# A change to a kernel

A Trainium2 kernel in Tile. Each change is traced through the code before it is run; then its result is given, and at the end why.

## The inputs

From the reference program:

~~~python
D_MODEL = 1024
BATCH = 1
SEQ = 2048
DEPTH = 1
MIX_WIDTH = D_MODEL
SB_WIDTH = D_MODEL // 2
SB_HEADS = 8
SB_HEAD_DIM = SB_WIDTH // SB_HEADS
POOL_WIDTH = MIX_WIDTH - SB_WIDTH
POOL_WINDOWS = (2, 4, 8, 16)
POOL_GROUPS = len(POOL_WINDOWS)
POOL_GROUP_DIM = POOL_WIDTH // POOL_GROUPS
IN_WIDTH = 3 * SB_WIDTH + POOL_WIDTH
D_FF = -(-8 * D_MODEL // (3 * 256)) * 256
Q_BLOCK = 128
N_MOD = 6
EPS = 1e-6
kernel_name = "hybrid_stickbreak_pool_block"
_drawn_inputs = setup_inputs
def setup_inputs(seed: int = 0) -> dict:
    key = jax.random.key(seed)
    ks = jax.random.split(key, 16)
    f32 = jnp.float32
    def nrm(k, shape, fan_in):
        return jax.random.normal(k, shape, f32) * fan_in ** -0.5
    def gain(k):
        return 1.0 + 0.05 * jax.random.normal(k, (DEPTH, D_MODEL), f32)
    return {
        "x": jax.random.normal(ks[0], (BATCH, SEQ, D_MODEL), f32),
        "c": jax.random.normal(ks[1], (BATCH, D_MODEL), f32),
        "w_cond": nrm(ks[2], (DEPTH, D_MODEL, N_MOD * D_MODEL), D_MODEL),
        "b_cond": 0.01 * jax.random.normal(ks[3], (DEPTH, N_MOD * D_MODEL), f32),
        "g_mix_pre": gain(ks[4]),
        "g_mix_post": gain(ks[5]),
        "w_in": nrm(ks[6], (DEPTH, D_MODEL, IN_WIDTH), D_MODEL),
        "w_pool": nrm(ks[7], (DEPTH, POOL_GROUPS, POOL_GROUP_DIM, POOL_GROUP_DIM), POOL_GROUP_DIM),
        "pool_scale": 1.0 + 0.1 * jax.random.normal(ks[8], (DEPTH, POOL_WIDTH), f32),
        "w_out": nrm(ks[9], (DEPTH, MIX_WIDTH, D_MODEL), MIX_WIDTH),
        "g_ffn_pre": gain(ks[10]),
        "g_ffn_post": gain(ks[11]),
        "w_gate": nrm(ks[12], (DEPTH, D_MODEL, D_FF), D_MODEL),
        "w_up": nrm(ks[13], (DEPTH, D_MODEL, D_FF), D_MODEL),
        "w_down": nrm(ks[14], (DEPTH, D_FF, D_MODEL), D_FF),
    }
def setup_inputs(seed=0):
    import zlib
    import numpy as np
    out = dict(_drawn_inputs(seed))
    spreads = {}
    factors = {'b_cond': 3.724}
    for name, (base, spread) in spreads.items():
        noise = np.random.default_rng([zlib.crc32(name.encode()), seed]).standard_normal(out[name].shape)
        drawn = base * np.exp(spread * noise) if base else spread * noise
        out[name] = __import__('jax').numpy.asarray(drawn.astype(out[name].dtype))
    for name, factor in factors.items():
        out[name] = (out[name] * factor).astype(out[name].dtype)
    return out
~~~

## The kernel

This version passes the check below.

~~~python
from contextlib import ExitStack
import concourse.bass as bass
import concourse.tile as tile
from concourse import mybir
from concourse.masks import make_identity
from concourse._compat import with_exitstack
F32 = mybir.dt.float32
F32R = mybir.dt.float32r
AF = mybir.ActivationFunctionType
ALU = mybir.AluOpType
ET = mybir.EngineType
PSUM = bass.MemoryType.PSUM
DRAM = bass.MemoryType.DRAM
P = 128
S = 2048
D = 1024
KC = D // P
HEADS = 8
DH = 64
SBW = 512
NG = 4
DFF = 2816
NF = DFF // P
TB = 512
NTB = S // TB
NT = S // P
EPS = 1e-6
NEG = -1e30
YGAP = 2
WT = 4
LAG = 2
OFF = 7
@with_exitstack
def block_kernel(ctx, tc, x, c, w_cond, b_cond, g_mix_pre, g_mix_post, w_in, w_pool,
                 pool_scale, w_out, g_ffn_pre, g_ffn_post, w_gate, w_up, w_down, out):
    nc = tc.nc
    CS, WS, WOS = nc.gpsimd, nc.gpsimd, 4
    xf = x[0]
    of = out[0]
    w_cond, w_in, w_out = w_cond[0], w_in[0], w_out[0]
    w_gate, w_up, w_down = w_gate[0], w_up[0], w_down[0]
    w_pool = w_pool[0]
    def raw(ap):
        return ap.bitcast(F32)
    def split(hi, lo, src, low=nc.vector):
        nc.scalar.copy(hi, src)
        low.tensor_tensor(lo, src, raw(hi), ALU.subtract)
    def rows(w):
        return w.rearrange("(kc p) n -> p kc n", p=P)
    def mm3(ps, terms, first=True, last=True):
        n = len(terms)
        for i, ((lh, ll), (rh, rl)) in enumerate(terms):
            nc.tensor.matmul(ps, lh, rh, start=first and i == 0, stop=False)
            nc.tensor.matmul(ps, lh, rl, start=False, stop=False)
            nc.tensor.matmul(ps, ll, rh, start=False, stop=last and i == n - 1)
    def open_pool(stack, name, bufs=1, side=None):
        kw = {"side": side} if side else {}
        return stack.enter_context(tc.tile_pool(name=name, bufs=bufs, reuse_waits="tile", **kw))
    dram = ctx.enter_context(tc.tile_pool(name="dram", bufs=1, space=DRAM))
    const = ctx.enter_context(tc.tile_pool(name="const", bufs=1))
    def dt(name, shape):
        return dram.tile(shape, F32, tag=name, name=name)
    qd = [[dt(f"qd{i}_{tb}", [2, P, TB]) for tb in range(NTB)] for i in range(4)]
    kd = [[dt(f"kd{i}_{tb}", [2, P, TB]) for tb in range(NTB)] for i in range(4)]
    vd = [dt(f"vd{i}", [TB, HEADS, P]) for i in range(NTB)]
    mtd = [dt(f"mtd{i}", [KC, P, TB]) for i in range(NTB)]
    x1d = [dt(f"x1d{i}", [P, D]) for i in range(NT)]
    h2d = [dt(f"h2d{i}", [P, KC, P]) for i in range(NT // 2)]
    f0d = [dt(f"f0d{i}", [P, TB]) for i in range(NT // 2)]
    gmd = dt("gmd", [P, D])
    gfd = dt("gfd", [P, D])
    ident = const.tile([P, P], F32, tag="ident", name="ident")
    make_identity(nc, ident)
    mhalf = const.tile([P, 1], F32, tag="mhalf", name="mhalf")
    nc.vector.memset(mhalf, -0.5)
    mods = {n: const.tile([P, KC], F32, tag=n, name=n) for n in ("am", "bm", "af", "bf")}
    def rstd_of(pool, ss, name):
        v = pool.tile([P, 1], F32, tag="rs_v", bufs=2, name=f"{name}_v")
        nc.vector.tensor_scalar(v, ss, 1.0 / D, EPS, ALU.mult, ALU.add)
        r = pool.tile([P, 1], F32, tag="rs_r", bufs=2, name=f"{name}_r")
        nc.gpsimd.tensor_tensor(r, v, mhalf, ALU.pow)
        return r
    def modulated_t(pool, new_ps, xs, a, b, name):
        for half in range(2):
            pt = new_ps(f"{name}_pt{half}")
            for j in range(4):
                kc = 4 * half + j
                nc.tensor.transpose(pt[:, j * P:(j + 1) * P], xs[:, kc * P:(kc + 1) * P], ident)
            h32 = pool.tile([P, 4, P], F32, tag="h32", bufs=3, name=f"{name}_h{half}")
            for j in range(4):
                kc = 4 * half + j
                if half:
                    nc.scalar.activation(h32[:, j, :], pt[:, j * P:(j + 1) * P], AF.Identity,
                                         bias=b[:, kc:kc + 1], scale=a[:, kc:kc + 1])
                else:
                    nc.vector.tensor_scalar(h32[:, j, :], pt[:, j * P:(j + 1) * P],
                                            a[:, kc:kc + 1], b[:, kc:kc + 1], ALU.mult, ALU.add)
            yield slice(4 * half, 4 * half + 4), h32
    ph1 = ExitStack()
    order = ExitStack()
    order.enter_context(tc.manual_schedule(engines={ET.PE, ET.Activation, ET.DVE, ET.Pool}))
    psp = ph1.enter_context(tc.tile_pool(name="ps1", bufs=2, space=PSUM, reuse_waits="tile"))
    c1 = open_pool(ph1, "c1")
    wst = open_pool(ph1, "wst", bufs=2)
    up = open_pool(ph1, "up")
    def psum(tag, bufs, name):
        return psp.tile([P, TB], F32, tag=tag, bufs=bufs, name=name)
    mm_ps = lambda name: psum("mm", 2, name)
    z_ps = lambda name: psum("z", 2, name)
    t_ps = lambda name: psum("wt", 2, name)
    av_ps = lambda name: psum("av", 2, name)
    ident_r = c1.tile([P, P], F32R, tag="ident_r", name="ident_r")
    nc.vector.tensor_copy(ident_r, ident)
    ones = c1.tile([P, P], F32, tag="ones", name="ones")
    nc.vector.memset(ones, 1.0)
    neg32 = c1.tile([P, P], F32, tag="neg32", name="neg32")
    nc.gpsimd.memset(neg32, 0.0)
    nc.gpsimd.affine_select(out=neg32, in_=neg32, compare_op=ALU.is_gt, fill=NEG, base=0,
                            pattern=[[-1, P]], channel_multiplier=1)
    neg_r = c1.tile([P, P], F32R, tag="neg_r", name="neg_r")
    nc.vector.tensor_copy(neg_r, neg32)
    rcnt = c1.tile([P, 16], F32, tag="rcnt", name="rcnt")
    for j in range(16):
        nc.gpsimd.memset(rcnt[:, j:j + 1], 1.0 / (j + 1))
    colv = c1.tile([P, 68], F32, tag="colv", name="colv")
    cs = c1.tile([P, KC], F32, tag="cs", name="cs")
    wp = [(c1.tile([P, P], F32R, tag=f"wph{g}", name=f"wph{g}"),
           c1.tile([P, P], F32R, tag=f"wpl{g}", name=f"wpl{g}")) for g in range(NG)]
    halo = [c1.tile([P, 16], F32, tag=f"halo{g}", name=f"halo{g}") for g in range(NG)]
    hts = ExitStack()
    ha = open_pool(hts, "ha", side="right")
    hb = open_pool(hts, "hb", side="right")
    pro = ExitStack()
    hc = open_pool(pro, "hc", side="right")
    tokp = open_pool(pro, "tok", bufs=2, side="right")
    condst = ExitStack()
    cond = open_pool(condst, "cond", bufs=2, side="right")
    ht = {}
    lows = []
    c_sb = cond.tile([P, KC], F32, tag="c", bufs=1, name="c_sb")
    nc.sync.dma_start(c_sb, c[0].rearrange("(p kc) -> p kc", p=P))
    vrows = cond.tile([P, P], F32, tag="vrows", bufs=1, name="vrows")
    nc.sync.dma_start(vrows[0:48, :], b_cond[0].rearrange("(r q) -> r q", q=P))
    nc.sync.dma_start(vrows[48:56, :], g_mix_pre[0].rearrange("(r q) -> r q", q=P))
    nc.sync.dma_start(vrows[56:64, :], g_ffn_pre[0].rearrange("(r q) -> r q", q=P))
    nc.sync.dma_start(vrows[64:68, :], pool_scale[0].rearrange("(r q) -> r q", q=P))
    nc.scalar.activation(cs, c_sb, AF.Sigmoid)
    nc.vector.tensor_tensor(cs, cs, c_sb, ALU.mult)
    tv = t_ps("tv")
    nc.tensor.transpose(tv[:, 0:68], vrows[0:68, :], ident[0:68, 0:68])
    nc.vector.tensor_copy(colv, tv[:, 0:68])
    wc_rows = w_cond.rearrange("(p kc) n -> p kc n", p=P)
    def cond_step(acc, part, kc):
        wc = cond.tile([P, D], F32, tag="wc", bufs=4, name=f"wc{part}_{kc}")
        nc.sync.dma_start(wc, wc_rows[:, kc, part * D:(part + 1) * D])
        if kc == 0:
            nc.vector.tensor_scalar_mul(acc, wc, cs[:, 0:1])
        elif part > 1 and kc % 2:
            nc.scalar.mul(wc, wc, cs[:, kc:kc + 1])
            nc.gpsimd.tensor_tensor(acc, acc, wc, ALU.add)
        else:
            nc.vector.scalar_tensor_tensor(acc, wc, cs[:, kc:kc + 1], acc, ALU.mult, ALU.add)
    def new_acc(part):
        return cond.tile([P, D], F32, tag="acc", bufs=2, name=f"acc{part}")
    def column_part(acc, part, dst):
        ps = t_ps(f"cp{part}")
        for kc in range(KC):
            nc.tensor.matmul(ps[:, kc:kc + 1], acc[:, kc * P:(kc + 1) * P], ones[:, 0:1],
                             start=True, stop=True)
        nc.vector.tensor_tensor(dst, ps[:, 0:KC], colv[:, part * KC:(part + 1) * KC], ALU.add)
    def scale_part(acc, part, dst, g0):
        column_part(acc, part, dst)
        nc.vector.scalar_tensor_tensor(dst, dst, 1.0, colv[:, g0:g0 + KC], ALU.add, ALU.mult)
    def gate_part(acc, part, g_post, dst):
        g = cond.tile([1, D], F32, tag="grow", bufs=1, name=f"gr{part}")
        nc.sync.dma_start(g, g_post)
        b = cond.tile([1, D], F32, tag="brow", bufs=1, name=f"br{part}")
        nc.sync.dma_start(b, b_cond[:, part * D:(part + 1) * D])
        o = cond.tile([P, D], F32, tag="wc", bufs=4, name=f"go{part}")
        for half in range(2):
            cols = slice(half * TB, (half + 1) * TB)
            ps = z_ps(f"gp{part}_{half}")
            nc.tensor.matmul(ps, ones, acc[:, cols], start=True, stop=False)
            nc.tensor.matmul(ps, ones[0:1, :], b[0:1, cols], start=False, stop=True)
            pg = z_ps(f"gg{part}_{half}")
            nc.tensor.matmul(pg, ones[0:1, :], g[0:1, cols], start=True, stop=True)
            nc.scalar.copy(o[:, cols], ps)
            nc.vector.tensor_tensor(o[:, cols], o[:, cols], pg, ALU.mult)
        nc.sync.dma_start(dst, o)
    def rest_of_cond():
        for part in (2, 3, 4, 5):
            acc = new_acc(part)
            for kc in range(KC):
                yield lambda: cond_step(acc, part, kc)
            for _ in range(1):
                yield lambda: None
            if part == 2:
                yield lambda: gate_part(acc, part, g_mix_post, gmd)
            elif part == 3:
                yield lambda: column_part(acc, part, mods["bf"])
            elif part == 4:
                yield lambda: scale_part(acc, part, mods["af"], 56)
            else:
                yield lambda: gate_part(acc, part, g_ffn_post, gfd)
    def normed_rows(tb, j, xs=None):
        t0 = tb * TB + j * P
        xt = tokp.tile([P, D], F32, tag="xt", name=f"xt{tb}_{j}")
        nc.sync.dma_start(xt, xf[t0:t0 + P, :])
        if xs is None:
            xs = tokp.tile([P, D], F32, tag="xs", name=f"xs{tb}_{j}")
        ss = tokp.tile([P, 1], F32, tag="ss", name=f"ss{tb}_{j}")
        nc.scalar.activation(xs, xt, AF.Square, accum_out=ss)
        r = rstd_of(tokp, ss, f"x{tb}_{j}")
        nc.vector.tensor_scalar_mul(xs, xt, r)
        return xs
    def new_tokens(tb):
        pool = {0: ha, 1: hc, 2: hb, 3: ha}[tb]
        ht[tb] = (pool.tile([P, KC, TB], F32R, tag="hi", name=f"hth{tb}"),
                  pool.tile([P, KC, TB], F32R, tag="lo", name=f"htl{tb}"))
    def put_tokens(tb, j, xs):
        hi, lo = ht[tb]
        cols = slice(j * P, (j + 1) * P)
        for kcs, h32 in modulated_t(tokp, t_ps, xs, mods["am"], mods["bm"], f"x{tb}_{j}"):
            eng = nc.gpsimd if kcs.start == 0 else nc.vector
            def low(h=hi[:, kcs, cols], l=lo[:, kcs, cols], src=h32, eng=eng):
                nc.scalar.copy(h, src)
                eng.tensor_tensor(l, src, raw(h), ALU.subtract)
            lows.append(low)
            if len(lows) > 1:
                lows.pop(0)()
            yield
        if j == 3:
            lows.pop(0)()
    def token_ops(tb, normed=None):
        new_tokens(tb)
        for j in range(4):
            if normed is None:
                xs = normed_rows(tb, j)
                yield
            else:
                xs = normed[j]
            yield from put_tokens(tb, j, xs)
    def store_qk(tb, ps, dst, name):
        eh = wst.tile([P, TB], F32R, tag="eh", bufs=1, name=f"{name}_{tb}h")
        el = wst.tile([P, TB], F32R, tag="el", bufs=1, name=f"{name}_{tb}l")
        split(eh, el, ps)
        nc.sync.dma_start(dst[tb][0], raw(eh))
        nc.sync.dma_start(dst[tb][1], raw(el))
    def pool_ops(tb, ps, g):
        win = 2 << g
        u = up.tile([P, 16 + TB], F32, tag="u", name=f"u{g}_{tb}")
        def take():
            nc.scalar.copy(u[:, 16:], ps)
            nc.gpsimd.tensor_copy(u[:, 0:16], halo[g])
            nc.gpsimd.tensor_copy(halo[g], u[:, TB:TB + 16])
        yield take
        prev, step, ahead, n = u, 1, 1, 0
        while step < win:
            cur = up.tile([P, 16 + TB], F32, tag=f"us{n % 2}", name=f"us{g}_{tb}_{step}")
            yield lambda: nc.vector.tensor_tensor(cur[:, ahead:], prev[:, ahead:],
                                                  prev[:, ahead - step:16 + TB - step], ALU.add)
            prev, step, ahead, n = cur, 2 * step, ahead + 2 * step, n + 1
        m = up.tile([P, TB], F32, tag="um", name=f"um{g}_{tb}")
        def mean():
            nc.vector.scalar_tensor_tensor(m, prev[:, 16:], 1.0 / win, u[:, 16:], ALU.mult, ALU.subtract)
            if tb == 0:
                first = up.tile([P, 16], F32, tag="uf", name=f"uf{g}")
                nc.vector.tensor_tensor(first[:, 0:win], prev[:, 16:16 + win], rcnt[:, 0:win], ALU.mult)
                nc.vector.tensor_tensor(m[:, 0:win], first[:, 0:win], u[:, 16:16 + win], ALU.subtract)
        yield mean
        mh = up.tile([P, TB], F32R, tag="umh", name=f"umh{g}_{tb}")
        ml = up.tile([P, TB], F32R, tag="uml", name=f"uml{g}_{tb}")
        yield lambda: split(mh, ml, m)
        for _ in range(YGAP):
            yield lambda: None
        def finish():
            py = mm_ps(f"y{g}_{tb}")
            mm3(py, [(wp[g], (mh, ml))])
            y = up.tile([P, TB], F32, tag="um", name=f"uy{g}_{tb}")
            nc.vector.tensor_scalar_mul(y, py, colv[:, 64 + g:65 + g])
            nc.sync.dma_start(mtd[tb][4 + g], y)
        yield finish
    small, urgent = [], []
    def run_small():
        if urgent:
            urgent.pop(0)()
        elif small:
            op = next(small[0], None)
            if op is None:
                small.pop(0)
                run_small()
            else:
                op()
    base = {"q": 0, "k": SBW, "u": 3 * SBW}
    def chunk_load(chunk, th):
        kind, m = chunk
        nm = f"w{kind}{m}_{th}"
        w32 = wst.tile([P, KC, P], F32, tag="w32", name=f"{nm}_32")
        n0 = base[kind] + m * P
        nc.sync.dma_start(w32, rows(w_in)[:, :, n0:n0 + P])
        return (w32, wst.tile([P, KC, P], F32R, tag="wh", name=f"{nm}_h"),
                wst.tile([P, KC, P], F32R, tag="wl", name=f"{nm}_l"))
    def chunk_split(c, part):
        ks = slice(2 * part, 2 * part + 2)
        split(c[1][:, ks, :], c[2][:, ks, :], c[0][:, ks, :], nc.gpsimd)
    def pieces(th, chunks, tasks, loaded):
        loaded = dict(enumerate(loaded))
        for i, (n, tb) in enumerate(tasks):
            kind, m = chunks[n]
            hi, lo = ht[tb]
            nxt = tasks[i + 1][0] if i + 1 < len(tasks) else n
            if nxt != n and nxt not in loaded:
                loaded[nxt] = chunk_load(chunks[nxt], th)
                coming = loaded[nxt]
            else:
                coming = None
            w = loaded[n]
            ps = mm_ps(f"{kind}{m}_{tb}")
            for k in range(KC):
                mm3(ps, [((w[1][:, k, :], w[2][:, k, :]), (hi[:, k, :], lo[:, k, :]))],
                    first=k == 0, last=k == KC - 1)
                if coming and k % 2 == 0:
                    chunk_split(coming, k // 2)
                if k == KC - 1:
                    if kind == "u":
                        ops = pool_ops(tb, ps, m)
                        urgent.append(next(ops))
                        small.append(ops)
                    else:
                        urgent.append(lambda a=(tb, ps, (qd if kind == "q" else kd)[m], f"{kind}{m}"): store_qk(*a))
                run_small()
                yield
    def v_pieces(wvs, pool):
        for tb in range(NTB):
            hi, lo = ht[tb]
            for j in range(4):
                ps = mm_ps(f"v{tb}_{j}")
                cols = slice(j * P, (j + 1) * P)
                for k in range(KC):
                    mm3(ps, [((hi[:, k, cols], lo[:, k, cols]), (wvs[0][:, k, :], wvs[1][:, k, :]))],
                        first=k == 0, last=k == KC - 1)
                    if k == KC - 1:
                        urgent.append(lambda a=(tb, j, ps, pool): store_v(*a))
                    run_small()
                    yield
    def store_v(tb, j, ps, pool):
        ve = pool.tile([P, HEADS, 2, DH], F32R, tag="ve", bufs=1, name=f"ve{tb}_{j}")
        split(ve[:, :, 0, :], ve[:, :, 1, :], ps.rearrange("p (h d) -> p h d", d=DH))
        nc.sync.dma_start(vd[tb][j * P:(j + 1) * P], raw(ve.rearrange("p h l d -> p h (l d)")))
    def drain_small():
        while small or urgent:
            run_small()
    def weave(main, sides):
        for n, _ in enumerate(main):
            for ops, first, every in sides:
                if n >= first and (n - first) % every == 0:
                    next(ops, None)
        for ops, _, _ in sides:
            for _ in ops:
                pass
    def rest_of_cond_ops():
        for op in rest_of_cond():
            op()
            yield
    chunks = [("u", g) for g in range(NG)] + [(kind, hp) for hp in range(4) for kind in "qk"]
    early = [hb.tile([P, 4, D], F32, tag=tag, name=f"early_{tag}") for tag in ("hi", "lo")]
    for g in range(NG):
        nc.gpsimd.memset(halo[g], 0.0)
    new_tokens(0)
    ready = [normed_rows(0, j, early[0][:, j, :]) for j in range(4)]
    loaded = [chunk_load(chunks[0], 0)]
    acc0, acc1 = new_acc(0), new_acc(1)
    for kc in range(KC):
        cond_step(acc0, 0, kc)
        if kc % 2:
            chunk_split(loaded[0], kc // 2)
    column_part(acc0, 0, mods["bm"])
    for kc in range(KC):
        cond_step(acc1, 1, kc)
    scale_part(acc1, 1, mods["am"], 48)
    loaded.append(chunk_load(chunks[1], 0))
    ready1 = []
    for j in range(4):
        for _ in put_tokens(0, j, ready[j]):
            pass
        chunk_split(loaded[1], j)
        ready1.append(normed_rows(1, j, early[1][:, j, :]))
    for g in range(NG):
        w32 = cond.tile([P, P], F32, tag="wp32", name=f"wp32_{g}")
        nc.sync.dma_start(w32, w_pool[g])
        split(wp[g][0], wp[g][1], w32, nc.gpsimd)
    tasks = [(0, 0), (1, 0), (0, 1), (1, 1)] + [(n, tb) for n in range(2, len(chunks)) for tb in range(2)]
    token1 = token_ops(1, ready1)
    next(token1)
    wvs = []
    def v_weight_ops():
        condst.close()
        pool = open_pool(pro, "wv", bufs=2, side="right")
        wvs.extend((pool, pool.tile([P, KC, SBW], F32R, tag="wvh", bufs=1, name="wvh"),
                    pool.tile([P, KC, SBW], F32R, tag="wvl", bufs=1, name="wvl")))
        for j in range(4):
            cols = slice(j * P, (j + 1) * P)
            w32 = pool.tile([P, KC, P], F32, tag="wv32", bufs=1, name=f"wv32_{j}")
            nc.sync.dma_start(w32, rows(w_in)[:, :, 2 * SBW + j * P:2 * SBW + (j + 1) * P])
            yield
            for part in range(4):
                ks = slice(2 * part, 2 * part + 2)
                split(wvs[1][:, ks, cols], wvs[2][:, ks, cols], w32[:, ks, :])
                yield
    weave(pieces(0, chunks, tasks, loaded),
          [(token1, 0, 2), (rest_of_cond_ops(), 26, 3), (token_ops(2), 100, 6), (v_weight_ops(), 150, 2)])
    drain_small()
    weave(v_pieces(wvs[1:], wvs[0]), [(token_ops(3), 34, 4)])
    drain_small()
    pro.close()
    att = open_pool(ph1, "att", bufs=2)
    kv = {}
    def block_loads(h, tb):
        hp, j = h // 2, h % 2
        r = slice(j * DH, (j + 1) * DH)
        kt = att.tile([P, TB], F32R, tag="kt", bufs=6, name=f"kt{h}_{tb}")
        vt = att.tile([P, 4, P], F32R, tag="vt", bufs=6, name=f"vt{h}_{tb}")
        kv[h, tb] = kt, vt
        qt = att.tile([P, 2, TB], F32R, tag="qt", name=f"qt{h}_{tb}")
        for l in range(2):
            half = slice(l * DH, (l + 1) * DH)
            nc.sync.dma_start(raw(qt[half]), qd[hp][tb][:, r, :].rearrange("l d t -> d l t"))
            nc.sync.dma_start(raw(kt[half]), kd[hp][tb][l, r, :])
        nc.sync.dma_start(raw(vt), vd[tb][:, h, :].rearrange("(b p) e -> p b e", p=P))
        return qt
    qts, prevs, avs, wss = {}, {}, {}, {}
    def weights_step(u, i):
        h, tb, sc = u
        diag = sc == tb
        kt, qt = kv[h, sc][0], qts[h, tb]
        L = (i + 1) * P if diag else TB
        nm = f"{h}_{tb}_{sc}_{i}"
        z = z_ps(f"z{nm}")
        keys = kt[:, 0:L]
        nc.tensor.matmul(z[:, 0:L], qt[:, 0, i * P:(i + 1) * P], keys, start=True, stop=False)
        nc.tensor.matmul(z[:, 0:L], qt[:, 1, i * P:(i + 1) * P], keys, start=False, stop=not diag)
        if diag:
            nc.tensor.matmul(z[:, i * P:L], ident_r, neg_r, start=False, stop=True)
        sg = att.tile([P, TB], F32, tag="sg", bufs=5, name=f"sg{nm}")
        nc.scalar.activation(sg[:, 0:L], z[:, 0:L], AF.Sigmoid, scale=0.125)
        nc.scalar.activation(z[:, 0:L], z[:, 0:L], AF.Sigmoid, scale=-0.125)
        pr = att.tile([P, TB + 1], F32, tag="pr", bufs=6, name=f"pr{nm}")
        if diag:
            nc.vector.memset(pr[:, L:L + 1], 1.0)
        else:
            nc.vector.tensor_copy(pr[:, L:L + 1], prevs[i][:, 0:1])
        nc.vector.tensor_tensor_scan(pr[:, 0:L][:, ::-1], z[:, 0:L][:, ::-1], sg[:, 0:L],
                                     pr[:, L:L + 1], ALU.mult, ALU.bypass)
        w = att.tile([P, TB], F32, tag="w", bufs=OFF + 4, name=f"w{nm}")
        nc.gpsimd.tensor_tensor(w[:, 0:L], sg[:, 0:L], pr[:, 1:L + 1], ALU.mult)
        prevs[i] = pr
        wss.setdefault(u, []).append(w)
    def turn_step(u, b):
        h, tb, sc = u
        i0 = b if sc == tb else 0
        lo0 = i0 * P
        nm = f"{h}_{tb}_{sc}_{b}"
        wt = t_ps(f"wt{nm}")
        for i in range(i0, 4):
            nc.tensor.transpose(wt[:, i * P:(i + 1) * P], wss[u][i][:, b * P:(b + 1) * P], ident)
        wh = att.tile([P, TB], F32R, tag="wth", bufs=WT, name=f"wth{nm}")
        wl = att.tile([P, TB], F32R, tag="wtl", bufs=WT, name=f"wtl{nm}")
        split(wh[:, lo0:], wl[:, lo0:], wt[:, lo0:])
        return wh, wl, lo0
    def values_step(u, b, wh, wl, lo0):
        h, tb, sc = u
        hp, j = h // 2, h % 2
        first = sc == tb and b == 0
        last = sc == 0 and b == 3
        if first:
            avs[h, tb] = av_ps(f"av{h}_{tb}")
        av = avs[h, tb]
        vb = kv[h, sc][1][:, b, :]
        nc.tensor.matmul(av[:, lo0:], vb, wh[:, lo0:], start=first, stop=False)
        nc.tensor.matmul(av[:, lo0:], vb, wl[:, lo0:], start=False, stop=last)
        if last:
            o1 = att.tile([DH, TB], F32, tag="o1", bufs=1, name=f"o1_{h}_{tb}")
            nc.scalar.copy(o1, av[DH:P, :])
            nc.vector.tensor_tensor(o1, av[0:DH, :], o1, ALU.add)
            nc.sync.dma_start(mtd[tb][hp, j * DH:(j + 1) * DH, :], o1)
    def unit_loads(u):
        h, tb, sc = u
        if sc == tb:
            qts[h, tb] = block_loads(h, tb)
    chunks = []
    for hp in range(4):
        chunks += [("q", hp), ("k", hp)]
        chunks += [("u", g) for g in {1: (0, 1), 3: (2, 3)}.get(hp, ())]
    def fillers():
        first = chunk_load(chunks[0], 1)
        for part in range(4):
            chunk_split(first, part)
        yield from pieces(1, chunks, [(n, tb) for n in range(len(chunks)) for tb in (2, 3)], [first])
        while small or urgent:
            run_small()
            yield
    fill = fillers()
    N_PIECES = 8 * 2 * len(chunks) + 10
    units = [(h, tb, sc) for h in range(HEADS) for tb in range(NTB) for sc in range(tb, -1, -1)]
    area = [2.5 if tb == sc else 4.0 for _, tb, sc in units]
    opst = ExitStack()
    wo, wo_next = None, 0
    END = 68
    START = 34
    for _ in range(START):
        next(fill)
    taken = START
    steps = [(u, i) for u in units for i in range(4)]
    waiting = []
    spent = 0.0
    for n in range(len(steps) + OFF):
        if n < len(steps):
            u, i = steps[n]
            if i == 0:
                unit_loads(u)
            weights_step(u, i)
            spent += 2.5 if u[1] == u[2] else 4.0
        if len(waiting) > LAG:
            values_step(*waiting.pop(0))
        if n >= OFF:
            u, b = steps[n - OFF]
            waiting.append((u, b, *turn_step(u, b)))
        goal = START + (N_PIECES - START) * spent / (4 * sum(area[:END]))
        while fill is not None and taken < goal:
            taken += 1
            if next(fill, 0) == 0:
                fill = None
        if fill is None and wo is None:
            hts.close()
            wop = open_pool(opst, "wo", side="right")
            wo = [(wop.tile([P, D], F32R, tag=f"woh{k}", name=f"woh{k}"),
                   wop.tile([P, D], F32R, tag=f"wol{k}", name=f"wol{k}")) for k in range(KC)]
        elif wo is not None and wo_next < KC and n % WOS == 0:
            w32 = wst.tile([P, D], F32, tag="w32", name=f"wo32_{wo_next}")
            nc.sync.dma_start(w32, w_out[wo_next * P:(wo_next + 1) * P, :])
            split(wo[wo_next][0], wo[wo_next][1], w32, WS)
            wo_next += 1
    for a in waiting:
        values_step(*a)
    assert fill is None and wo_next == KC
    order.close()
    ph1.close()
    psf = ctx.enter_context(tc.tile_pool(name="psf", bufs=8, space=PSUM, reuse_waits="tile"))
    f_ps = lambda name: psf.tile([P, TB], F32, tag="mm", name=name)
    ring = open_pool(ctx, "ring", bufs=2)
    SBT = S // 2
    NTS = SBT // P
    def ring_w(src, n):
        w32 = ring.tile([P, KC * P], F32, tag="w32", name=f"{n}_32")
        nc.sync.dma_start(w32.rearrange("p (k n) -> p k n", k=src.shape[1]), src)
        wh = ring.tile([P, KC * P], F32R, tag="wh", name=f"{n}_h")
        wl = ring.tile([P, KC * P], F32R, tag="wl", name=f"{n}_l")
        split(wh, wl, w32)
        return [w.rearrange("p (k n) -> p k n", k=src.shape[1]) for w in (wh, wl)]
    def new_h2(stack, sb):
        pool = open_pool(stack, f"h2{sb}")
        return (pool.tile([P, KC, SBT], F32R, tag="hi", name=f"h2h{sb}"),
                pool.tile([P, KC, SBT], F32R, tag="lo", name=f"h2l{sb}"))
    h2st = ExitStack()
    h2 = new_h2(h2st, 0)
    op2st = ExitStack()
    op = open_pool(op2st, "op2", bufs=2)
    gm = op.tile([P, D], F32, tag="gm", bufs=1, name="gm")
    nc.sync.dma_start(gm, gmd)
    def mix(T):
        tb, cols = T // 4, slice((T % 4) * P, (T % 4 + 1) * P)
        m32 = op.tile([P, KC, P], F32, tag="m32", bufs=1, name=f"m32_{T}")
        nc.sync.dma_start(m32, mtd[tb][:, :, cols].rearrange("k p t -> p k t"))
        mh = op.tile([P, KC, P], F32R, tag="mh", name=f"mh_{T}")
        ml = op.tile([P, KC, P], F32R, tag="ml", name=f"ml_{T}")
        split(mh, ml, m32)
        xt = op.tile([P, D], F32, tag="xt", bufs=3, name=f"xr{T}")
        nc.sync.dma_start(xt, xf[T * P:(T + 1) * P, :])
        pss = []
        for nh in range(2):
            ps = f_ps(f"mix{T}_{nh}")
            cs2 = slice(nh * TB, (nh + 1) * TB)
            mm3(ps, [((mh[:, k, :], ml[:, k, :]), (wo[k][0][:, cs2], wo[k][1][:, cs2])) for k in range(KC)])
            pss.append(ps)
        return xt, pss
    def after_mix(T, xt, pss):
        ss = op.tile([P, 2], F32, tag="ss", name=f"mss{T}")
        x1 = op.tile([P, D], F32, tag="x1", name=f"x1_{T}")
        halves = [slice(nh * TB, (nh + 1) * TB) for nh in range(2)]
        for nh in range(2):
            nc.scalar.activation(x1[:, halves[nh]], pss[nh], AF.Square, accum_out=ss[:, nh:nh + 1])
        nc.vector.tensor_tensor(ss[:, 0:1], ss[:, 0:1], ss[:, 1:2], ALU.add)
        r = rstd_of(op, ss[:, 0:1], f"mr{T}")
        for nh in range(2):
            nc.vector.scalar_tensor_tensor(x1[:, halves[nh]], pss[nh], r, gm[:, halves[nh]], ALU.mult, ALU.mult)
            nc.gpsimd.tensor_tensor(x1[:, halves[nh]], x1[:, halves[nh]], xt[:, halves[nh]], ALU.add)
        nc.sync.dma_start(x1d[T], x1)
        xs = op.tile([P, D], F32, tag="xt", bufs=3, name=f"x1s{T}")
        s2 = op.tile([P, 1], F32, tag="s2", name=f"s2_{T}")
        nc.scalar.activation(xs, x1, AF.Square, accum_out=s2)
        r2 = rstd_of(op, s2, f"fr{T}")
        nc.vector.tensor_scalar_mul(xs, x1, r2)
        return xs
    def put_h2(T, xs):
        cols = slice(T * P, (T + 1) * P)
        for kcs, h32 in modulated_t(op, f_ps, xs, mods["af"], mods["bf"], f"f{T}"):
            if T < NTS:
                split(h2[0][:, kcs, cols], h2[1][:, kcs, cols], h32)
            else:
                nc.sync.dma_start(h2d[T - NTS][:, kcs, :], h32)
    late = []
    for T in range(NT):
        m = mix(T)
        if T == NT - 1:
            opst.close()
        late.append((T, after_mix(T, *m)))
        if len(late) > 1:
            put_h2(*late.pop(0))
    def gate_up(sb, h2, G, tmp, before=None):
        for f in range(NF):
            pr = {}
            for wname, src in (("g", w_gate), ("u", w_up)):
                wh, wl = ring_w(rows(src)[:, :, f * P:(f + 1) * P], f"w{wname}{sb}_{f}")
                for tb in range(2):
                    cols = slice(tb * TB, (tb + 1) * TB)
                    ps = f_ps(f"ff{wname}{sb}_{f}_{tb}")
                    mm3(ps, [((wh[:, k, :], wl[:, k, :]), (h2[0][:, k, cols], h2[1][:, k, cols])) for k in range(KC)])
                    if wname == "g":
                        s = tmp.tile([P, TB], F32, tag="s", bufs=2, name=f"s{sb}_{f}_{tb}")
                        nc.scalar.activation(s, ps, AF.Silu)
                        pr[tb] = s
                    else:
                        nc.vector.tensor_tensor(G[:, f, cols], pr[tb], ps, ALU.mult)
    def down(sb, G, tmp, dn, between=None):
        gf = dn.tile([P, D], F32, tag="gf", bufs=1, name=f"gf{sb}")
        nc.sync.dma_start(gf, gfd)
        ss = dn.tile([P, NTS, 2], F32, tag="fss", bufs=1, name=f"fss{sb}")
        wd_rows = w_down.rearrange("(f p) n -> p f n", p=P)
        def first_half(t, ps):
            y = dn.tile([P, D], F32, tag="y", bufs=(2, 5)[sb], name=f"y0{sb}_{t}")
            nc.vector.tensor_copy(y[:, 0:TB], ps)
            nc.sync.dma_start(f0d[t], y[:, 0:TB])
            nc.scalar.activation(y[:, TB:], y[:, 0:TB], AF.Square, accum_out=ss[:, t, 0:1])
            nc.vector.tensor_scalar(ss[:, t, 0:1], ss[:, t, 0:1], 1.0 / D, EPS, ALU.mult, ALU.add)
        def fetch(t):
            x1 = dn.tile([P, D], F32, tag="x1", name=f"x1b{sb}_{t}")
            nc.sync.dma_start(x1, x1d[sb * NTS + t])
            y = dn.tile([P, D], F32, tag="y", bufs=(2, 5)[sb], name=f"y1{sb}_{t}")
            nc.sync.dma_start(y[:, 0:TB], f0d[t])
            return x1, y
        def norm(t, ps, x1, y):
            nc.scalar.activation(y[:, TB:], ps, AF.Square, accum_out=ss[:, t, 1:2])
            nc.vector.scalar_tensor_tensor(ss[:, t, 1:2], ss[:, t, 1:2], 1.0 / D, ss[:, t, 0:1], ALU.mult, ALU.add)
            nc.gpsimd.tensor_tensor(ss[:, t, 0:1], ss[:, t, 1:2], mhalf, ALU.pow)
        def finish(t, ps, x1, y):
            T = sb * NTS + t
            r = ss[:, t, 0:1]
            nc.vector.scalar_tensor_tensor(y[:, TB:], ps, r, gf[:, TB:], ALU.mult, ALU.mult)
            nc.vector.tensor_tensor(y[:, TB:], y[:, TB:], x1[:, TB:], ALU.add)
            nc.sync.dma_start(of[T * P:(T + 1) * P, TB:], y[:, TB:])
            nc.vector.scalar_tensor_tensor(y[:, 0:TB], y[:, 0:TB], r, gf[:, 0:TB], ALU.mult, ALU.mult)
            add = nc.vector if T == NT - 1 else nc.gpsimd
            add.tensor_tensor(y[:, 0:TB], y[:, 0:TB], x1[:, 0:TB], ALU.add)
            nc.sync.dma_start(of[T * P:(T + 1) * P, 0:TB], y[:, 0:TB])
        def g_split(pool, bufs, f, th):
            cols = slice(th * TB, (th + 1) * TB)
            gh = pool.tile([P, TB], F32R, tag="gh", bufs=bufs, name=f"gh{sb}_{nh}_{f}_{th}")
            gl = pool.tile([P, TB], F32R, tag="gl", bufs=bufs - 1, name=f"gl{sb}_{nh}_{f}_{th}")
            split(gh, gl, G[:, f, cols])
            return gh, gl
        def add_block(ps, i, f, g, w):
            cols = slice(i * P, (i + 1) * P)
            mm3(ps, [((g[0][:, cols], g[1][:, cols]), (w[0][:, f % 2, :], w[1][:, f % 2, :]))],
                first=f == 0, last=f == NF - 1)
        for nh in range(2):
            pss = [f_ps(f"dn{sb}_{nh}_{t}") for t in range(NTS)]
            held = 4 if sb == 1 and nh == 1 else 0
            kept = []
            for fp in range(NF // 2):
                w = ring_w(wd_rows[:, 2 * fp:2 * fp + 2, nh * TB:(nh + 1) * TB], f"wd{sb}_{nh}_{fp}")
                for f in (2 * fp, 2 * fp + 1):
                    if f >= NF - held:
                        kept.append((f, [g_split(dn, 2 * held + 1, f, th) for th in range(2)], w))
                        continue
                    for th in range(2):
                        g = g_split(tmp, 3, f, th)
                        for i in range(4):
                            add_block(pss[4 * th + i], i, f, g, w)
            if nh == 0 and between is not None:
                between()
            if nh == 0:
                for t in range(NTS):
                    first_half(t, pss[t])
                continue
            ahead = (1, 5)[sb]
            ready = [fetch(t) for t in range(ahead)]
            late = []
            with tc.manual_schedule(engines={ET.Activation, ET.DVE, ET.Pool}) if sb == 1 else ExitStack():
                for t in range(NTS):
                    for f, g, w in kept:
                        add_block(pss[t], t % 4, f, g[t // 4], w)
                    norm(t, pss[t], *ready[0])
                    late.append((t, pss[t], *ready.pop(0)))
                    if len(late) > sb:
                        finish(*late.pop(0))
                    if t + ahead < NTS:
                        ready.append(fetch(t + ahead))
                for a in late:
                    finish(*a)
    gst = ExitStack()
    put_h2(*late.pop(0))
    op2st.close()
    tmp = open_pool(gst, "tmp", side="right")
    gpool = open_pool(gst, "G", side="right")
    for sb in range(2):
        G = gpool.tile([P, NF, SBT], F32, tag="G", name=f"G{sb}")
        gate_up(sb, h2, G, tmp)
        h2st.close()
        with ExitStack() as dst:
            if sb == 0:
                h2st = ExitStack()
                h2 = new_h2(h2st, 1)
            dn = open_pool(dst, f"dn{sb}", bufs=(1, 5)[sb])
            def load_h2():
                for t in range(NTS):
                    hs = dn.tile([P, D], F32, tag="y", bufs=(2, 5)[sb], name=f"h2s{t}").rearrange("p (k t) -> p k t", k=KC)
                    nc.sync.dma_start(hs, h2d[t])
                    split(h2[0][:, :, t * P:(t + 1) * P], h2[1][:, :, t * P:(t + 1) * P], hs)
            down(sb, G, tmp, dn, load_h2 if sb == 0 else None)
    h2st.close()
    gst.close()
_INS = ["x", "c", "w_cond", "b_cond", "g_mix_pre", "g_mix_post", "w_in", "w_pool", "pool_scale",
        "w_out", "g_ffn_pre", "g_ffn_post", "w_gate", "w_up", "w_down"]
_OUT = ((1, S, D), "float32")
def kernel(**inputs):
    import numpy as _np
    import concourse.bacc as _bacc
    from concourse.bass_utils import run_bass_kernel_spmd as _run
    nc = _bacc.Bacc("TRN2", target_bir_lowering=False, num_devices=1)
    arrays, args = {}, []
    for name in _INS:
        a = _np.ascontiguousarray(inputs[name])
        arrays[f"in_{name}_dram"] = a
        args.append(nc.dram_tensor(f"in_{name}_dram", a.shape, mybir.dt.from_np(a.dtype), kind="ExternalInput").ap())
    o = nc.dram_tensor("out_0_dram", _OUT[0], F32, kind="ExternalOutput").ap()
    with tile.TileContext(nc) as tc:
        block_kernel(tc, *args, o)
    r = _run(nc, [arrays], core_ids=[0])
    return r.results[0]["out_0_dram"]
~~~

## The check

Each version is built for the chip and then run in the instruction-level simulator with its race detector on. The run must end, and the outputs must be finite and agree with the reference within bounds. A version can fail by a data race, a semaphore race, a deadlock, NaN or inf, wrong values, a read of memory that it has not written, or a refusal by the build. The simulator fills memory that was never written with NaN and refuses most reads of bytes that still belong to an earlier tile. Tile gives a tile its slot at its first write; tiles of one tag take their slots in the order in which the code first writes them, while other ready work may be reordered; a deadlock over slots is found when the kernel is built. The race detector takes semaphore waits and drains, with what follows from them, as order. Queue order serves between TensorE's matmuls and transposes, except in the row-tile case below; on another engine it does not order a compute instruction's write after an earlier compute instruction's read, whatever the distance. It also counts as data races, when nothing orders them, two engines on one PSUM bank and 32-partition quadrant, reads included; two matmuls from different row tiles of one tiling mode into one bank and quadrant; and two Pool instructions in which different Q7 cores both read or both write the same 16 partitions, the cores being counted from each operand's start partition. A wait on an engine's compute instruction covers its earlier compute instructions. Most reads of SBUF or PSUM bytes last written under another tensor's name are refused, padding included.

## Change 1, to the kernel above

~~~diff
--- before.py
+++ after.py
@@ -26,7 +26,8 @@
 NT = S // P
 EPS = 1e-6
 NEG = -1e30
-YGAP = 2
+YGAP = 3
+T1 = 1
 WT = 4
 LAG = 2
 OFF = 7
@@ -231,15 +232,14 @@
             yield
         if j == 3:
             lows.pop(0)()
-    def token_ops(tb, normed=None):
+    def token_ops(tb, into=None):
         new_tokens(tb)
+        xs = normed_rows(tb, 0, into and into[0])
+        yield
         for j in range(4):
-            if normed is None:
-                xs = normed_rows(tb, j)
-                yield
-            else:
-                xs = normed[j]
+            nxt = normed_rows(tb, j + 1, into and into[j + 1]) if j < 3 else None
             yield from put_tokens(tb, j, xs)
+            xs = nxt
     def store_qk(tb, ps, dst, name):
         eh = wst.tile([P, TB], F32R, tag="eh", bufs=1, name=f"{name}_{tb}h")
         el = wst.tile([P, TB], F32R, tag="el", bufs=1, name=f"{name}_{tb}l")
@@ -379,19 +379,17 @@
         cond_step(acc1, 1, kc)
     scale_part(acc1, 1, mods["am"], 48)
     loaded.append(chunk_load(chunks[1], 0))
-    ready1 = []
     for j in range(4):
         for _ in put_tokens(0, j, ready[j]):
             pass
-        chunk_split(loaded[1], j)
-        ready1.append(normed_rows(1, j, early[1][:, j, :]))
     for g in range(NG):
         w32 = cond.tile([P, P], F32, tag="wp32", name=f"wp32_{g}")
         nc.sync.dma_start(w32, w_pool[g])
         split(wp[g][0], wp[g][1], w32, nc.gpsimd)
     tasks = [(0, 0), (1, 0), (0, 1), (1, 1)] + [(n, tb) for n in range(2, len(chunks)) for tb in range(2)]
-    token1 = token_ops(1, ready1)
+    token1 = token_ops(1, [early[1][:, j, :] for j in range(4)])
     next(token1)
+    split1 = (chunk_split(loaded[1], part) for part in range(4))
     wvs = []
     def v_weight_ops():
         condst.close()
@@ -408,7 +406,7 @@
                 split(wvs[1][:, ks, cols], wvs[2][:, ks, cols], w32[:, ks, :])
                 yield
     weave(pieces(0, chunks, tasks, loaded),
-          [(token1, 0, 2), (rest_of_cond_ops(), 26, 3), (token_ops(2), 100, 6), (v_weight_ops(), 150, 2)])
+          [(split1, 0, 1), (token1, 1, T1), (rest_of_cond_ops(), 26, 3), (token_ops(2), 100, 6), (v_weight_ops(), 150, 2)])
     drain_small()
     weave(v_pieces(wvs[1:], wvs[0]), [(token_ops(3), 34, 4)])
     drain_small()
~~~

### Trace

**Step 1. The hunks.**
- Constants: `YGAP` goes from 2 to 3, and `T1 = 1` is new. YGAP sets the empty ops between `split(mh, ml, m)` and `finish` in `pool_ops`, which uses the tags `u`, `us0`, `us1`, `um`, `uf`, `umh`, `uml` of pool `up`.
- `token_ops`: takes `into`, and norms row block j+1 before `put_tokens` of block j. Touches tokp tags `xt`, `xs`, `ss`, `rs_v`, `rs_r`.
- Prologue: `chunk_split(loaded[1], j)` and the `ready1` norms leave the tb=0 loop.
- `token1` gets four views of `early[1]`; `split1` is a lazy generator of four chunk splits.
- `weave`: `(split1, 0, 1)` is added and token1 becomes `(token1, 1, T1)`.

**Step 2. Are chunk 1's split weights ready in time?** Task t covers n = 8t..8t+7. `split1` runs at n = 0, 1, 2, 3 and covers all eight k slices. Task 1, `(1, 0)`, first reads `w[1]` and `w[2]` of chunk 1 at n=8. The generator reads the outer `loaded`; the dict of that name inside `pieces` is local. Chunk 2 loads at task 3 (n=24), after chunk 0's last use at n=23, so two slots suffice. Closed.

**Step 3. Is ht[1] complete before its first read?** `next(token1)` emits `new_tokens(1)` and the norm of row 0. Each later trip gives one half of a `put_tokens`: n=1..8 give eight halves, and n=9 runs the last `lows.pop(0)()`. Task 2, `(0, 1)`, first reads ht[1] at n=16. Closed by `if j == 3: lows.pop(0)()` at n=9.

**Step 4. early[1] and hb.** `into and into[0]` tests a list or None, never an AP. Row j+1 of `early[1]` is written before it is transposed one j later. ht[2] shares the `hi` and `lo` slots of hb; its first write comes at n=112, while the last transpose of `early[1]` is at n=8. Both tiles take 16 KiB per partition.

**Step 5. Tokp slots with the look-ahead.** For tb 2 and 3, `xs` of j and of j+1 are live together: two, with bufs=2. The norm of j+2 follows the transposes of j in emission, so its wait is on earlier work. Trips for token_ops(2) are n=100..154 out of 192; for token_ops(3) n=34..70, and ht[3] is read from n=96. ht[3] is first written at n=42, after ht[0]'s last read at 31. No fault.

**Step 6. YGAP: does `u` still turn over?** `open_pool(ph1, "up")` has bufs=1, so `u` has one slot. The writer is `take`: `nc.scalar.copy(u[:, 16:], ps)`; the last reader is `mean` on VectorE. `urgent` runs `take` in the k=7 piece of its task, leaving seven `run_small` calls (k=0..6) before the next u task's `take`. After `take`, group g needs g+1 adds, mean, split, YGAP empties and finish: 7, 8, 9, 10 ops now against 6, 7, 8, 9 before. The suspicion: does a `take` get ahead of the previous `mean`?

First weave:
- take0 n=7; ops 8–14 finish it.
- take1 (u1) n=15; 16–22 do seven of eight, finish at 24.
- take2 (u0) 23; 25–30, finish 32.
- take3 (u1) 31; 33–38, then 40, 41.
- take4 (u2) 39; 42–46 are three adds, mean, split; 48–51 the rest.
- take5 (u2) 47; 52–54 are three adds only.
- take6 (u3) 55, while mean5 comes at 56.

So the slot is asked for before its last reader is emitted.

**Step 7. Does that inversion already close a cycle?** take6 waits on ScalarE for mean5 on VectorE. Between 55 and 56 VectorE gets nothing that depends on ScalarE work behind take6: the sides run at 53 and, after the mean, at 56. mean5 can run. Then 57–61 end gen5, 62 is gen6's first add, take7 is 63, and mean6 is 67 after adds at 64–66. The cond trip at 65 is index 13, part 3, kc=3: a ScalarE `mul` and a Pool add. The VectorE op that needs it, kc=4, comes at 68, one piece after mean6. No cycle in the first weave, though narrowly.

**Step 8. The second pass, in the attention loop.** The chunks are q0 k0 q1 k1 u0 u1 q2 k2 q3 k3 u2 u3, each for tb 2 and 3, so u2 fills pieces 160–175 and u3 176–191. Earlier `small` work is gone by then, since the q and k tasks add only `store_qk`.
- take u2/tb2: 167; 168–174 do three adds, mean, split, two empties.
- take u2/tb3: 175; 176 empty, 177 finish, 178–182 three adds, mean, split.
- take u3/tb2: 183; 184–187 three empties and finish; 188–190 adds 1 to 3.
- take u3/tb3: 191; add 4 is 192 and mean is 193.

With YGAP=2, the same count gives 184–185 for gap and finish, then 186–190 for four adds and the mean, just before 191. The old value fitted with nothing spare.

**Step 9. What is emitted between pieces 191 and 193?** The loop takes pieces while `taken < goal`. The sum of `area[:68]` is 6·34 + 26 = 230, so goal rises by 168·4/920 = 0.73 per full step, or 0.46 per diagonal one. That is below one piece per step, so at least one `weights_step` falls between pieces 191 and 193. It emits on ScalarE `nc.scalar.activation(z[:, 0:L], z[:, 0:L], AF.Sigmoid, scale=-0.125)`, behind the `take` copy, and on VectorE `tensor_tensor_scan`, which reads that z and precedes add 4 and the mean.

`manual_schedule(engines={ET.PE, ET.Activation, ET.DVE, ET.Pool})` covers both engines, so the emitted order is read as holding on each; the Trainium skill's PSUM page also calls the ScalarE and VectorE queues strict FIFO. Then:
- the `take` copy into `u` waits for the old `u`'s release, that is the mean;
- the mean waits behind the scan on VectorE;
- the scan waits for the sigmoid;
- the sigmoid stands behind the `take` copy on ScalarE.

A closed ring, which no timing opens.

**Step 10. Remaining places.** `um` serves m and then y in sequence within one generator, and generators run one at a time from `small[0]`, so that tag stays ordered. The `h32` tag has three slots and at most two pending. `mm` PSUM slots are freed by earlier work, apart from the `take` already in the ring.

**Step 11. Weighing.** The token and split moves hold up. The one extra empty op pushes the mean of u3/tb2 behind the next `take` and an attention scan, with a single `u` slot. Forecast: a slot deadlock, expected to be found when the kernel is built. The remaining doubt is whether the manual schedule really pins both engines' order.

Verdict before the run: it deadlocks (chance of passing: 5 in 100).

### Result

The version deadlocked.

~~~text
DeadlockException: Deadlock detected!
Tile wo32_2_10420 (needed by I-10421, InstDMACopy from kernel.py::538) is waiting for a slot of tag 'w32' of pool 'wst' (bufs=2); all of that tag's slots are held by wo32_0_10225, wo32_1_10325.
Tile kt7_2_10295 (needed by I-10299, InstDMACopy from kernel.py::426) is waiting for a slot of tag 'kt' of pool 'att' (bufs=6); all of that tag's slots are held by kt6_0_8981, kt6_1_9085, kt6_2_9298, kt6_3_9592, kt7_0_9976, kt7_1_10083.
Tile vt7_2_10296 (needed by I-10302, InstDMACopy from kernel.py::427) is waiting for a slot of tag 'vt' of pool 'att' (bufs=6); all of that tag's slots are held by vt6_0_8982, vt6_1_9086, vt6_2_9299, vt6_3_9593, vt7_0_9977, vt7_1_10084.
Tile qt7_0_9978 (needed by I-9979, InstDMACopy from kernel.py::425) is waiting for a slot of tag 'qt' of pool 'att' (bufs=2); all of that tag's slots are held by qt6_2_9300, qt6_3_9594.
Tile u3_3_9405 (needed by I-9406, InstTensorCopy from kernel.py::253) is waiting for a slot of tag 'u' of pool 'up' (bufs=1); all of that tag's slots are held by u3_2_8977.
Tile z6_2_1_2_9455 (needed by I-9456, InstMatmult from kernel.py::438) is waiting for a slot of tag 'z' of pool 'ps1' (bufs=2); all of that tag's slots are held by z6_2_1_0_9409, z6_2_1_1_9433.
If the tiles on a line above must be live at the same time, raise bufs= for their tag or give some of them another tag.
  line 744, in kernel: with tile.TileContext(nc) as tc:
~~~

## Trying a fix

Steps 6, 8 and 9 found this. The message's u3_3, held off by u3_2 in the single `u` slot, is the take at piece 191 before the mean at 193. The z6_2_1 line shows the attention part stalled; the wst and att lines follow. `YGAP = 3` sets it off. A repair must emit that mean before 191. A second slot costs 2112 bytes of scarce SBUF.

~~~diff
--- before.py
+++ after.py
@@ -27,5 +27,5 @@
 EPS = 1e-6
 NEG = -1e30
-YGAP = 3
+YGAP = 2
 T1 = 1
 WT = 4
~~~

With two empties, u3/tb2 runs gap and finish of its predecessor at 184 and 185, four adds at 186 to 189 and the mean at 190, before the take at 191. In the first weave mean5 comes at 52 and mean6 at 62, before the takes at 55 and 63, so both inversions vanish. No space is added. The look-ahead norms, lazy splits and `T1 = 1` stay; a fault hidden in them is the remaining risk. Chance of passing: 93 in 100.

The patched version passed the check.

The run confirms that the single changed line suffices, with the look-ahead norms, `split1` and `T1 = 1` kept; the patched version was not run on a chip. It cures the fault and adds no wait. The try's "A repair must emit that mean before 191" is too strict: a mean emitted after the `take` but ahead of the next `weights_step` would not stand behind a scan that needs a sigmoid queued behind the `take`. It gives up the change's longer gap between the split and `finish`. The run does not test a second `u` slot, so whether SBUF would hold it stays open. No other printed place needs mending.

## Why change 1 failed

The deciding rule comes from the code: `manual_schedule` names ScalarE and VectorE, so emitted order holds on both. A write into a one-slot tag waits for the old tile's last reader; if that reader is emitted after the write, it must not stand behind work on its own engine that needs something queued behind the write. Three weights steps, which bring `spent` to 866, 870 and 874, fall between the `take` at piece 191 and the mean at 193. Before the change the fourth add and `mean` filled pieces 189 and 190, with no piece to spare before `take`.

On a chip. The build stops while the instructions are being ordered, so no program exists and nothing reaches a chip.

The trace in hindsight. The forecast was right. Steps 6, 8 and 9 hold and decided it.

The result bears on the closing doubt, "whether the manual schedule really pins both engines' order": the blocked tiles fit a pinned order. Step 7's clean first weave agrees with the message, which names only the attention-loop tiles. The patched version passed with the token and split moves unchanged, which agrees with the closures of steps 2 to 5.

To carry over. When a delay count is raised in a queue of deferred ops under a manual schedule, recount for every group whether the last reader of a one-slot tile is still emitted before the next tile's first write. If not, look for work of the reader's engine, emitted between the two, that needs something queued behind that write.
